# Two-layer block: pooling mixer, differential attention, gated merge, SwiGLU feed-forward

A Trainium2 kernel in Tile, and a series of changes to it. Each change is traced through the code, then its result is given.

The kernel streams weights in plan order, after the first four pieces through tag `raw`, splits pieces or their combinations into float32r high and low parts in `whi` and `wlo`, and forms each product of split operands from three matmuls accumulated in PSUM. Per layer it loops over four heads: `attention` builds queries, keys, values and scores by 128-token blocks, `merged` adds the pooled branch, and `project_out` adds the result to `res`. The feed-forward input product is a seven-product block scheme: `Quarters.put` prepares the activation combinations, and `Ffn` prepares the weight combinations and runs `first`, `second` and `rest`. A software `clock` and the heap `waiting` decide where deferred steps are traced among the products. Tile orders the engines by data dependencies and by the release of tag slots.

## The reference

~~~python
import math
import jax, jax.numpy as jnp
from jax import lax
import numpy as np
D_MODEL = 1024
BATCH = 1
SEQ = 512
DEPTH = 2
CHUNK = 64
QBLK = 128
POOL_WIDTH = D_MODEL
POOL_GROUPS = 4
POOL_GROUP = POOL_WIDTH // POOL_GROUPS
POOL_WINDOWS = (2, 4, 8, 16)
DIFF_QK_DIM = 128
DIFF_V_DIM = 2 * DIFF_QK_DIM
DIFF_HEADS = D_MODEL // DIFF_V_DIM
DIFF_QK_WIDTH = DIFF_HEADS * 2 * DIFF_QK_DIM
DIFF_V_WIDTH = DIFF_HEADS * DIFF_V_DIM
ROT_DIM = DIFF_QK_DIM // 4
ROPE_THETA = 500000.0
N_BRANCHES = 2
IN_WIDTH = POOL_WIDTH + 2 * DIFF_QK_WIDTH + DIFF_V_WIDTH + N_BRANCHES * D_MODEL
FFN_HIDDEN = -(-8 * D_MODEL // (3 * 256)) * 256
NORM_EPS = 1e-6
kernel_name = "hybrid_pool_diffattn_gated_block"
def rmsnorm(x, g):
    xf = x.astype(jnp.float32)
    y = xf * lax.rsqrt(jnp.mean(xf * xf, axis=-1, keepdims=True) + NORM_EPS)
    return (y * g.astype(jnp.float32)).astype(x.dtype)
def rotary_tables(seq, dtype):
    pos = jnp.arange(seq, dtype=jnp.float32)
    inv_freq = ROPE_THETA ** (-jnp.arange(0, ROT_DIM, 2, dtype=jnp.float32) / ROT_DIM)
    ang = pos[:, None] * inv_freq[None, :]
    return jnp.cos(ang).astype(dtype), jnp.sin(ang).astype(dtype)
def apply_partial_rotary(t, cos, sin):
    half = ROT_DIM // 2
    t1, t2, rest = t[..., :half], t[..., half:ROT_DIM], t[..., ROT_DIM:]
    return jnp.concatenate([t1 * cos - t2 * sin, t2 * cos + t1 * sin, rest], axis=-1)
def pool_mixer(u, w_pool, scale):
    b, s, _ = u.shape
    ug = u.reshape(b, s, POOL_GROUPS, POOL_GROUP)
    t_idx = jnp.arange(s, dtype=jnp.float32)[None, :, None]
    outs = []
    for gi, w in enumerate(POOL_WINDOWS):
        xg = ug[:, :, gi, :].astype(jnp.float32)
        c = jnp.cumsum(xg, axis=1)
        c_shift = jnp.pad(c, ((0, 0), (w, 0), (0, 0)))[:, :s]
        count = jnp.minimum(t_idx + 1.0, float(w))
        outs.append((c - c_shift) / count - xg)
    pooled = jnp.stack(outs, axis=2).astype(u.dtype)
    y = jnp.einsum('bsgc,gcd->bsgd', pooled, w_pool)
    return y.reshape(b, s, POOL_WIDTH) * scale
def diff_attention(q, k, v, lam):
    b, h, _, s, d = q.shape
    nblk = s // QBLK
    chunk_ids = jnp.arange(s) // CHUNK
    qb = q.reshape(b, h, 2, nblk, QBLK, d).transpose(3, 0, 1, 2, 4, 5)
    qc = chunk_ids.reshape(nblk, QBLK)
    scale = DIFF_QK_DIM ** -0.5
    neg = jnp.finfo(jnp.float32).min
    def one_block(args):
        qi, ci = args
        sc = jnp.einsum('bhcqd,bhckd->bhcqk', qi, k).astype(jnp.float32) * scale
        mask = ci[:, None] >= chunk_ids[None, :]
        p = jax.nn.softmax(jnp.where(mask, sc, neg), axis=-1)
        a = p[:, :, 0] - lam * p[:, :, 1]
        return jnp.einsum('bhqk,bhkv->bhqv', a.astype(v.dtype), v)
    out = lax.map(one_block, (qb, qc))
    return out.transpose(1, 2, 0, 3, 4).reshape(b, h, s, DIFF_V_DIM)
def setup_inputs(seed: int = 0) -> dict:
    key = jax.random.key(seed)
    ks = jax.random.split(key, 16)
    f32 = jnp.float32
    nrm = lambda k, shp, std: jax.random.normal(k, shp, f32) * std
    return {
        "x": jax.random.normal(ks[0], (BATCH, SEQ, D_MODEL), f32),
        "norm1_g": 1.0 + nrm(ks[1], (DEPTH, D_MODEL), 0.02),
        "w_in": nrm(ks[2], (DEPTH, D_MODEL, IN_WIDTH), D_MODEL ** -0.5),
        "q_norm_g": 1.0 + nrm(ks[3], (DEPTH, DIFF_QK_DIM), 0.02),
        "k_norm_g": 1.0 + nrm(ks[4], (DEPTH, DIFF_QK_DIM), 0.02),
        "lam_q1": nrm(ks[5], (DEPTH, DIFF_QK_DIM), 0.1),
        "lam_k1": nrm(ks[6], (DEPTH, DIFF_QK_DIM), 0.1),
        "lam_q2": nrm(ks[7], (DEPTH, DIFF_QK_DIM), 0.1),
        "lam_k2": nrm(ks[8], (DEPTH, DIFF_QK_DIM), 0.1),
        "subln_g": 1.0 + nrm(ks[9], (DEPTH, DIFF_V_DIM), 0.02),
        "pool_w": nrm(ks[10], (DEPTH, POOL_GROUPS, POOL_GROUP, POOL_GROUP), POOL_GROUP ** -0.5),
        "pool_scale": 1.0 + nrm(ks[11], (DEPTH, POOL_WIDTH), 0.02),
        "w_out": nrm(ks[12], (DEPTH, D_MODEL, D_MODEL), D_MODEL ** -0.5),
        "norm2_g": 1.0 + nrm(ks[13], (DEPTH, D_MODEL), 0.02),
        "w_ffn_in": nrm(ks[14], (DEPTH, D_MODEL, 2 * FFN_HIDDEN), D_MODEL ** -0.5),
        "w_ffn_out": nrm(ks[15], (DEPTH, FFN_HIDDEN, D_MODEL), FFN_HIDDEN ** -0.5),
    }
def reference(x, norm1_g, w_in, q_norm_g, k_norm_g, lam_q1, lam_k1, lam_q2, lam_k2,
              subln_g, pool_w, pool_scale, w_out, norm2_g, w_ffn_in, w_ffn_out):
    b, s, _ = x.shape
    cos, sin = rotary_tables(s, x.dtype)
    splits = np.cumsum([POOL_WIDTH, DIFF_QK_WIDTH, DIFF_QK_WIDTH, DIFF_V_WIDTH, D_MODEL]).tolist()
    for i in range(DEPTH):
        lam_init = 0.8 - 0.6 * math.exp(-0.3 * i)
        xn = rmsnorm(x, norm1_g[i])
        proj = xn @ w_in[i]
        u_pool, q, k, v, g_a, g_b = jnp.split(proj, splits, axis=-1)
        q = q.reshape(b, s, DIFF_HEADS, 2, DIFF_QK_DIM).transpose(0, 2, 3, 1, 4)
        k = k.reshape(b, s, DIFF_HEADS, 2, DIFF_QK_DIM).transpose(0, 2, 3, 1, 4)
        q = apply_partial_rotary(rmsnorm(q, q_norm_g[i]), cos, sin)
        k = apply_partial_rotary(rmsnorm(k, k_norm_g[i]), cos, sin)
        v = v.reshape(b, s, DIFF_HEADS, DIFF_V_DIM).transpose(0, 2, 1, 3)
        lam = (jnp.exp(jnp.sum(lam_q1[i].astype(jnp.float32) * lam_k1[i].astype(jnp.float32)))
               - jnp.exp(jnp.sum(lam_q2[i].astype(jnp.float32) * lam_k2[i].astype(jnp.float32)))
               + lam_init)
        o = diff_attention(q, k, v, lam)
        o = rmsnorm(o, subln_g[i]) * (1.0 - lam_init)
        attn_out = o.transpose(0, 2, 1, 3).reshape(b, s, DIFF_V_WIDTH)
        pool_out = pool_mixer(u_pool, pool_w[i], pool_scale[i])
        merged = jax.nn.sigmoid(g_a) * pool_out + jax.nn.sigmoid(g_b) * attn_out
        x = x + merged @ w_out[i]
        hn = rmsnorm(x, norm2_g[i])
        gate, up = jnp.split(hn @ w_ffn_in[i], 2, axis=-1)
        x = x + (jax.nn.silu(gate) * up) @ w_ffn_out[i]
    return x
_drawn_inputs = setup_inputs
def setup_inputs(seed=0):
    import zlib
    import numpy as np
    out = dict(_drawn_inputs(seed))
    spreads = {}
    factors = {'q_norm_g': 6.743,
     'k_norm_g': 6.864,
     'lam_k2': 4.866,
     'subln_g': 5.255,
     'pool_scale': 4.975,
     'norm2_g': 3.154}
    for name, (base, spread) in spreads.items():
        noise = np.random.default_rng([zlib.crc32(name.encode()), seed]).standard_normal(out[name].shape)
        drawn = base * np.exp(spread * noise) if base else spread * noise
        out[name] = __import__('jax').numpy.asarray(drawn.astype(out[name].dtype))
    for name, factor in factors.items():
        out[name] = (out[name] * factor).astype(out[name].dtype)
    return out
~~~

## The kernel

This version passes the check below.

~~~python
import heapq
import math
from contextlib import ExitStack
import concourse.bass as bass
import concourse.tile as tile
from concourse import mybir
from concourse.masks import make_identity
from concourse._compat import with_exitstack
F32 = mybir.dt.float32
F32R = mybir.dt.float32r
AF = mybir.ActivationFunctionType
ALU = mybir.AluOpType
AX = mybir.AxisListType
PSUM = bass.MemoryType.PSUM
P = 128
D = 1024
S = 512
L = 2
NT = S // P
KD = D // P
QK = 128
VD = 256
CHUNK = 64
ROT = 32
HALF = ROT // 2
THETA = 500000.0
FF = 2816
EPS = 1e-6
WINDOWS = (2, 4, 8, 16)
MASKED = -3.0e38
RAWS, SPLITS = 7, 6
ROUNDS = ((0, 8), (8, 16), (16, 22))
R_QG, R_LAM, R_SG = 0, 256, 768
ORDER = (3, 2, 1, 0)
HIDDEN_AT = {0: "u", 2: "m", 4: "pr", 6: "us", 8: "mj", 10: "u", 12: "m", 14: "pr", 16: "us", 18: "u", 20: "m"}
QK_WAIT, SCORE_WAIT, PROB_WAIT, AV_WAIT, NORM_WAIT, MERGE_WAIT = 20400, 33600, 25200, 11400, 15000, 15000
def weight_plan():
    plan = []
    def block(name, layer, cols, k0=0, k1=KD):
        for k in range(k0, k1, 2):
            plan.append((name, layer, k, 2, cols))
    def span(*parts):
        return [c for a, n in parts for c in range(a, a + n)]
    def qk(j):
        return span((1024 + 256 * j, 256), (2048 + 256 * j, 256))
    def vg(j):
        return span((3072 + 256 * j, 256), (5120 + 256 * j, 256))
    def ug(j):
        return span((256 * j, 256), (4096 + 256 * j, 256))
    for layer in range(L):
        def out(heads):
            for cb in range(2):
                for j in heads:
                    block("w_out", layer, span((512 * cb, 512)), 2 * j, 2 * j + 2)
        for i, j in enumerate(ORDER):
            block("w_in", layer, qk(j))
            if i >= 2:
                out(ORDER[i - 2:i - 1])
            block("w_in", layer, vg(j))
            if i:
                block("w_in", layer, ug(ORDER[i - 1]))
        block("w_in", layer, ug(ORDER[3]))
        out(ORDER[2:])
        def ffn_in(f):
            gate, up = span((P * f, 256)), span((FF + P * f, 256))
            for k, cols in ((0, gate), (0, up), (4, up), (4, gate)):
                plan.append(("w_ffn_in", layer, k, 4, cols))
        def ffn_out(f0, f1):
            for cb in range(2):
                block("w_ffn_out", layer, span((512 * cb, 512)), f0, f1)
        for r, (f0, f1) in enumerate(ROUNDS):
            for f in range(f0, f1, 2):
                ffn_in(f)
                if r and f == f0:
                    ffn_out(*ROUNDS[r - 1])
        ffn_out(*ROUNDS[-1])
    return plan
@with_exitstack
def trunk_kernel(
    ctx: ExitStack,
    tc: tile.TileContext,
    x: bass.AP,
    wts: bass.AP,
    pool_w: bass.AP,
    gains: bass.AP,
    rows: bass.AP,
    scales: bass.AP,
    tables: bass.AP,
    out: bass.AP,
):
    nc = tc.nc
    const = ctx.enter_context(tc.tile_pool(name="const", bufs=1))
    sb = ctx.enter_context(tc.tile_pool(name="sb", bufs=1))
    ps = ctx.enter_context(tc.tile_pool(name="ps", bufs=1, space=PSUM))
    def mm_ps():
        return ps.tile([P, 512], F32, name="mm", tag="mm", bufs=3)
    def s_ps():
        return ps.tile([P, 512], F32, name="sc", tag="sc", bufs=2)
    def tr_ps():
        return ps.tile([P, 512], F32, name="tr", tag="tr", bufs=2)
    oy = ps.tile([P, 2, VD], F32, name="oy", tag="oy")
    turns = [0]
    def o_ps():
        turns[0] += 1
        return oy[:, turns[0] % 2, :]
    res = [sb.tile([P, D], F32, name=f"res{t}", tag=f"res{t}") for t in range(NT)]
    ident = const.tile([P, P], F32, name="ident")
    mhalf = const.tile([P, 4], F32, name="mhalf")
    scale = const.tile([P, L * KD], F32, name="scale")
    tab = const.tile([P, 2 * NT * ROT + 4 * 16], F32, name="tab")
    cos_t = tab[:, :NT * ROT].rearrange("p (t r) -> p t r", t=NT)
    sin_t = tab[:, NT * ROT:2 * NT * ROT].rearrange("p (t r) -> p t r", t=NT)
    inv_t = tab[:, 2 * NT * ROT:].rearrange("p (j c) -> p j c", j=4)
    qkg = [const.tile([P, 2 * QK], F32, name=f"qkg{i}") for i in range(L)]
    sg = [const.tile([P, VD], F32, name=f"sg{i}") for i in range(L)]
    lams = [sb.tile([P, 2, 2, QK], F32, name="lv", tag="up", bufs=2) for i in range(L)]
    neglam = [const.tile([P, 1], F32, name=f"nl{i}") for i in range(L)]
    def spread(row):
        return row.partition_broadcast(P)
    def lambdas():
        for layer in range(L):
            lam_init = 0.8 - 0.6 * math.exp(-0.3 * layer)
            lv, nl = lams[layer], neglam[layer]
            lp = sb.tile([P, 2, QK], F32, name="lp", tag="qn", bufs=3)
            nc.vector.tensor_mul(lp, lv[:, :, 0, :], lv[:, :, 1, :])
            l2 = const.tile([P, 2], F32, name=f"l2{layer}")
            nc.vector.tensor_reduce(l2, lp, axis=AX.X, op=ALU.add)
            nc.scalar.activation(l2, l2, AF.Exp)
            nc.vector.tensor_sub(nl, l2[:, 1:2], l2[:, 0:1])
            nc.vector.tensor_scalar_add(nl, nl, -lam_init)
    plan = weight_plan()
    at = [0]
    def split(hi, lo, src):
        ins = nc.scalar.copy(hi, src)
        nc.vector.tensor_sub(lo, src, hi.bitcast(F32))
        return ins
    def split_half(hi, lo, src):
        nc.scalar.activation(hi, src, AF.Copy, scale=0.5)
        nc.vector.scalar_tensor_tensor(lo, src, 0.5, hi.bitcast(F32), op0=ALU.mult, op1=ALU.subtract)
    def piece(raw=None):
        i = at[0]
        at[0] += 1
        if raw is None:
            raw = sb.tile([P, 2, 512], F32, name="raw", tag="raw", bufs=RAWS)
        nc.sync.dma_start(raw.rearrange("p a b -> p (a b)"), wts[i])
        hi = sb.tile([P, 2, 512], F32R, name="whi", tag="whi", bufs=SPLITS)
        lo = sb.tile([P, 2, 512], F32R, name="wlo", tag="wlo", bufs=SPLITS)
        split(hi, lo, raw)
        return [(hi[:, a, :], lo[:, a, :]) for a in range(2)]
    def loaded():
        i = at[0]
        at[0] += 1
        raw = sb.tile([P, 4, VD], F32, name="raw", tag="raw", bufs=RAWS)
        nc.sync.dma_start(raw.rearrange("p a b -> p (a b)"), wts[i])
        return i, raw
    def parts(src, piece_no=None):
        hi = sb.tile([P, 4, VD], F32R, name="whi", tag="whi", bufs=SPLITS)
        lo = sb.tile([P, 4, VD], F32R, name="wlo", tag="wlo", bufs=SPLITS)
        if piece_no is None:
            split(hi, lo, src)
        else:
            nc.scalar.copy(hi, src)
            nc.scalar.activation(lo, src, AF.Copy, scale=-1.0)
            nc.gpsimd.dma_start(lo.rearrange("p a b -> p (a b)"), wts[piece_no], accum_op=ALU.add)
        return hi, lo
    def wblock(n):
        return [pair for _ in range(n // 2) for pair in piece()]
    clock = [0]
    waiting = []
    count = [0]
    running = [False]
    def later(delay, what):
        heapq.heappush(waiting, (clock[0] + delay, count[0], what))
        count[0] += 1
    def run_due(done=None):
        if running[0]:
            return
        running[0] = True
        while waiting and (waiting[0][0] <= clock[0] if done is None else not done()):
            heapq.heappop(waiting)[2]()
        running[0] = False
        assert done is None or done()
    def product(acc, pairs):
        n = len(pairs)
        for i, ((ah, al), (bh, bl)) in enumerate(pairs):
            run_due()
            nc.tensor.matmul(acc, lhsT=ah, rhs=bh, start=i == 0, stop=False)
            nc.tensor.matmul(acc, lhsT=ah, rhs=bl, start=False, stop=False)
            nc.tensor.matmul(acc, lhsT=al, rhs=bh, start=False, stop=i == n - 1)
            clock[0] += 3 * acc.shape[-1]
    def pair_product(acc, a, b, start):
        for i in range(2):
            for k in range(4):
                run_due()
                ah, al = (x[:, k, i * P:(i + 1) * P] for x in a)
                bh, bl = (x[:, k, :] for x in b)
                nc.tensor.matmul(acc[:, i, :], lhsT=ah, rhs=bh, start=start and not i and not k, stop=False,
                                 skip_group_check=True)
                nc.tensor.matmul(acc[:, i, :], lhsT=ah, rhs=bl, start=False, stop=False, skip_group_check=True)
                nc.tensor.matmul(acc[:, i, :], lhsT=al, rhs=bh, start=False, stop=i == 1 and k == 3, skip_group_check=True)
                clock[0] += 3 * acc.shape[-1]
    def transpose(dst, src):
        nc.tensor.transpose(dst, src, ident)
        clock[0] += 2 * P
    def rsqrt_mean(ss, n, width, times=(1.0,)):
        r = sb.tile([P, width], F32, name="r", tag="r", bufs=4)
        part = width // len(times)
        for i, f in enumerate(times):
            cs = slice(i * part, (i + 1) * part)
            nc.vector.tensor_scalar(r[:, cs], ss[:, cs], 1.0 / (n * f * f), EPS / (f * f), op0=ALU.mult, op1=ALU.add)
        nc.gpsimd.tensor_tensor(r, r, mhalf[:, :width], op=ALU.pow)
        return r
    def small(name, width=1):
        return sb.tile([P, width], F32, name=name, tag=name, bufs=4)
    ready = set()
    def need(*keys):
        run_due(lambda: all(k in ready for k in keys))
    def gain_row(i):
        g = [sb.tile([P, 512], F32, name="g", tag="tb", bufs=2) for _ in range(2)]
        for h in range(2):
            nc.sync.dma_start(g[h], spread(gains[i][h * 512:(h + 1) * 512]))
        return g
    def normed(key, t, xh, xl, g, into=None):
        xs = sb.tile([P, D], F32, name="xs", tag="mj", bufs=2)
        ss = small("ss")
        nc.scalar.activation(xs, res[t], AF.Square, accum_out=ss)
        r = rsqrt_mean(ss, D, 1)
        for half in range(2):
            cs = slice(half * 512, (half + 1) * 512)
            scaled = nc.vector.scalar_tensor_tensor(xs[:, cs], res[t][:, cs], r, g[half], op0=ALU.mult, op1=ALU.mult)
        def turn():
            tvs = []
            for half in range(2):
                tp = tr_ps()
                for i in range(4):
                    k = half * 4 + i
                    transpose(tp[:, i * P:(i + 1) * P], xs[:, k * P:(k + 1) * P])
                tv = tp.rearrange("p (k c) -> p k c", k=4)
                tvs.append(tv)
                if into is None:
                    ks = slice(half * 4, half * 4 + 4)
                    copied = split(xh[:, ks, t * P:(t + 1) * P], xl[:, ks, t * P:(t + 1) * P], tv)
            if into is not None:
                copied = into(t, tvs)
            ready.add((key, t))
            return copied
        if key == "x0" and not t:
            return scaled, turn
        later(NORM_WAIT, turn)
    class Quarters:
        def __init__(self):
            four = [sb.tile([P, 4, 4, VD], F32R, name="xq" + p, tag="x" + p) for p in "hl"]
            two = [sb.tile([P, 2, 4, VD], F32R, name="xr" + p, tag="qk", bufs=2) for p in "hl"]
            one = [sb.tile([P, 4, VD], F32R, name="xt" + p, tag="v", bufs=2) for p in "hl"]
            self.b11, self.b21, self.b22, self.t1 = ([x[:, i] for x in four] for i in range(4))
            self.t2, self.t3 = ([x[:, i] for x in two] for i in range(2))
            self.t4 = one
            self.raw = {}
        def put(self, t, tvs):
            cs = slice(t % 2 * P, (t % 2 + 1) * P)
            def out(to, src):
                return split(to[0][:, :, cs], to[1][:, :, cs], src)
            if t < 2:
                for half, to in ((0, self.b11), (1, self.b21)):
                    raw = sb.tile([P, 4, P], F32, name="xw", tag=f"pr{half}", bufs=2)
                    nc.scalar.copy(raw, tvs[half])
                    self.raw[t, half] = raw
                    last = out(to, raw)
                return last
            r11, r21 = self.raw[t - 2, 0], self.raw[t - 2, 1]
            def temp(tag, bufs):
                return sb.tile([P, 4, P], F32, name="xd", tag=tag, bufs=bufs)
            t1, t2, t3, t4 = temp("qn", 3), temp("qn", 3), temp("ta", 2), temp("ta", 2)
            nc.vector.tensor_sub(t1, tvs[0], r11)
            nc.vector.tensor_sub(t2, tvs[1], t1)
            out(self.t2, t2)
            out(self.t1, t1)
            b22 = temp("qn", 3)
            nc.scalar.copy(b22, tvs[1])
            nc.vector.tensor_sub(t3, b22, tvs[0])
            out(self.b22, b22)
            out(self.t3, t3)
            nc.vector.tensor_sub(t4, r21, t2)
            return out(self.t4, t4)
    def new_xT():
        xh = sb.tile([P, KD, S], F32R, name="xh", tag="xh")
        xl = sb.tile([P, KD, S], F32R, name="xl", tag="xl")
        return xh, xl
    def pair(name, tag, n):
        return [sb.tile([P, n, S], F32R, name=name + part, tag=tag, bufs=2) for part in "hl"]
    def rotate(qn, t):
        ca = cos_t[:, t, :].unsqueeze(1).broadcast_to([P, 4, ROT])
        m1 = sb.tile([P, 4, ROT], F32, name="m1", tag="m1", bufs=2)
        m2 = sb.tile([P, 4, ROT], F32, name="m2", tag="m2", bufs=2)
        nc.vector.tensor_mul(m1, qn[:, :, :ROT], ca)
        for a in range(2):
            sa = sin_t[:, t, a * HALF:(a + 1) * HALF].unsqueeze(1).broadcast_to([P, 4, HALF])
            b = (1 - a) * HALF
            nc.vector.tensor_mul(m2[:, :, a * HALF:(a + 1) * HALF], qn[:, :, b:b + HALF], sa)
        nc.vector.tensor_add(qn[:, :, :ROT], m1, m2)
    def token(t):
        return slice(t * P, (t + 1) * P)
    nc.scalar.dma_start(res[0], x[token(0), :])
    ones = const.tile([1, P], F32, name="ones")
    row = sb.tile([1, D], F32, name="row", tag="raw", bufs=RAWS)
    nc.sync.dma_start(row, gains[0:1])
    make_identity(nc, ident)
    nc.gpsimd.memset(mhalf, -0.5)
    nc.vector.memset(ones, 1.0)
    g = [s_ps(), s_ps()]
    for h in range(2):
        nc.tensor.matmul(g[h], lhsT=ones, rhs=row[:, h * 512:(h + 1) * 512], start=True, stop=True)
    xh, xl = new_xT()
    scaled, turn0 = normed("x0", 0, xh, xl, g)
    raws = [sb.tile([P, 4, 512], F32, name="raw4", tag="qk", bufs=2) for _ in range(2)]
    raws = [raws[i // 2][:, i % 2 * 2:(i % 2 + 1) * 2, :] for i in range(4)]
    with tc.issue_after(scaled.ins):
        first = piece(raws[0])
    with tc.issue_after(turn0().ins):
        for i in range(1, 4):
            first += piece(raws[i])
            if i >= 2:
                nc.sync.dma_start(res[i - 1], x[token(i - 1), :])
                normed("x0", i - 1, xh, xl, g)
        nc.sync.dma_start(res[3], x[token(3), :])
        normed("x0", 3, xh, xl, g)
    nc.sync.dma_start(tab, tables)
    nc.sync.dma_start(scale, scales)
    for i in range(L):
        nc.sync.dma_start(qkg[i], spread(rows[i][R_QG:R_QG + 2 * QK]))
        nc.sync.dma_start(sg[i], spread(rows[i][R_SG:R_SG + VD]))
        nc.sync.dma_start(lams[i].rearrange("p a b c -> p (a b c)"), spread(rows[i][R_LAM:R_LAM + 4 * QK]))
    for layer in range(L):
        lam_init = 0.8 - 0.6 * math.exp(-0.3 * layer)
        def x_tok(t):
            return [(xh[:, k, token(t)], xl[:, k, token(t)]) for k in range(KD)]
        def x_all(t0=0, t1=NT):
            return [(xh[:, k, t0 * P:t1 * P], xl[:, k, t0 * P:t1 * P]) for k in range(KD)]
        def cut(pairs, c0, c1):
            return [(h[:, c0:c1], l[:, c0:c1]) for h, l in pairs]
        def attention(j, before, then):
            if before is not None:
                need(*((layer, before, "s", t) for t in range(NT)))
            qh, ql = pair("q", "qk", 4)
            mj = sb.tile([P, 2, S], F32, name="mj", tag="mj", bufs=2)
            def v_at(v, t):
                return v[:, t // 2, t % 2 * VD:(t % 2 + 1) * VD]
            def turn(t, qn):
                tp = tr_ps()
                for h in range(4):
                    transpose(tp[:, h * P:(h + 1) * P], qn[:, h, :])
                split(qh[:, :, token(t)], ql[:, :, token(t)], tp.rearrange("p (h c) -> p h c", h=4))
                later(SCORE_WAIT, lambda: scores(t))
            def scores(t):
                width = (t + 1) * P
                prob = []
                st = small("st", 2)
                mx = small("mx", 2)
                for c in range(2):
                    sc = s_ps()
                    product(sc[:, :width], [(
                        (qh[:, c, token(t)], ql[:, c, token(t)]), (qh[:, 2 + c, :width], ql[:, 2 + c, :width]))])
                    nc.vector.memset(sc[:CHUNK, width - CHUNK:width], MASKED)
                    nc.vector.tensor_reduce(mx[:, c:c + 1], sc[:, :width], axis=AX.X, op=ALU.max, negate=True)
                    pr = sb.tile([P, S], F32, name="pr", tag=f"pr{c}", bufs=2)
                    nc.scalar.activation(pr[:, :width], sc[:, :width], AF.Exp, bias=mx[:, c:c + 1], accum_out=st[:, c:c + 1])
                    prob.append(pr[:, :width])
                rc = small("rc", 2)
                nc.vector.reciprocal(rc, st)
                nc.vector.tensor_mul(rc[:, 1:2], rc[:, 1:2], neglam[layer])
                nc.vector.tensor_scalar_mul(prob[1], prob[1], rc[:, 1:2])
                nc.vector.scalar_tensor_tensor(prob[0], prob[0], rc[:, 0:1], prob[1], op0=ALU.mult, op1=ALU.add)
                later(PROB_WAIT, lambda: turn_prob(t, prob[0]))
                ready.add((layer, j, "s", t))
            def turn_prob(t, pr):
                tp = tr_ps()
                for k in range(t + 1):
                    transpose(tp[:, token(k)], pr[:, token(k)])
                ah = sb.tile([P, S], F32R, name="ah", tag="ah")
                al = sb.tile([P, S], F32R, name="al", tag="al")
                width = (t + 1) * P
                split(ah[:, :width], al[:, :width], tp[:, :width])
                later(AV_WAIT, lambda: weighted(t, ah, al))
            def weighted(t, ah, al):
                if (layer, j, "v", t) not in ready:
                    later(2400, lambda: weighted(t, ah, al))
                    return
                o = o_ps()
                product(o, [((ah[:, token(k)], al[:, token(k)]), (v_at(vh, k), v_at(vl, k))) for k in range(t + 1)])
                ss = small("sso")
                m = sb.tile([P, VD], F32, name="mt", tag="mt", bufs=3)
                nc.scalar.activation(m, o, AF.Square, accum_out=ss)
                r = rsqrt_mean(ss, VD, 1, (1.0 - lam_init,))
                nc.vector.scalar_tensor_tensor(m, o, r, sg[layer], op0=ALU.mult, op1=ALU.mult)
                nc.vector.scalar_tensor_tensor(m, tb[t // 2][:, t % 2, :], 1.0, m, op0=ALU.add, op1=ALU.mult)
                ready.add((layer, j, "o", t))
                later(MERGE_WAIT, lambda: turn_out(t, m))
            def turn_out(t, m):
                tp = tr_ps()
                for a in range(2):
                    transpose(tp[:, a * P:(a + 1) * P], m[:, a * P:(a + 1) * P])
                nc.scalar.copy(mj[:, :, token(t)], tp[:, :VD].rearrange("p (a c) -> p a c", a=2))
                ready.add((layer, j, "mj", t))
            w = wblock(KD) if layer or j != ORDER[0] else first
            for t in range(NT):
                need((f"x{layer}", t))
                acc = mm_ps()
                product(acc, list(zip(x_tok(t), w)))
                qn = sb.tile([P, 4, QK], F32, name="qn", tag="qn", bufs=3)
                ss = small("ss4", 4)
                for h in range(4):
                    nc.scalar.activation(qn[:, h, :], acc[:, h * QK:(h + 1) * QK], AF.Square, accum_out=ss[:, h:h + 1])
                r = rsqrt_mean(ss, QK, 4, (QK ** -0.5, 1.0))
                for h in range(4):
                    g = qkg[layer][:, h // 2 * QK:(h // 2 + 1) * QK]
                    nc.vector.scalar_tensor_tensor(
                        qn[:, h, :], acc[:, h * QK:(h + 1) * QK], r[:, h:h + 1], g, op0=ALU.mult, op1=ALU.mult)
                rotate(qn, t)
                later(QK_WAIT, lambda t=t, qn=qn: turn(t, qn))
                if not t and then is not None:
                    then()
            if before is not None:
                need(*((layer, before, "o", t) for t in range(NT)))
            vh, vl = pair("v", "v", 2)
            tb = [sb.tile([P, 2, VD], F32, name="tb", tag="tb", bufs=2) for _ in range(2)]
            w = wblock(KD)
            if not layer and j == ORDER[0]:
                lambdas()
            for t in range(NT):
                acc = mm_ps()
                product(acc, list(zip(x_tok(t), w)))
                split(v_at(vh, t), v_at(vl, t), acc[:, :VD])
                nc.scalar.activation(tb[t // 2][:, t % 2, :], acc[:, VD:], AF.Tanh, scale=0.5)
                ready.add((layer, j, "v", t))
            return mj
        def pool_weights(j):
            raw = sb.tile([P, 2, VD], F32, name="pwr", tag="raw", bufs=RAWS)
            nc.scalar.dma_start(raw.rearrange("p a b -> p (a b)"), pool_w[layer, j])
            hi = sb.tile([P, 2, VD], F32R, name="pwh", tag="pwh")
            lo = sb.tile([P, 2, VD], F32R, name="pwl", tag="pwl")
            split(hi, lo, raw)
            return [(hi[:, a, :], lo[:, a, :]) for a in range(2)]
        def windowed(j, c, acc, uh, ul):
            window = WINDOWS[j]
            up = sb.tile([P, 16 + S], F32, name="up", tag="up", bufs=2)
            nc.vector.memset(up[:, :16], 0.0)
            nc.scalar.copy(up[:, 16:], acc)
            prev, step, n = up, 1, 0
            while step < window:
                cur = sb.tile([P, 16 + S], F32, name="us", tag="us", bufs=2)
                nc.vector.memset(cur[:, :16], 0.0)
                nc.vector.tensor_add(cur[:, 16:], prev[:, 16:], prev[:, 16 - step:16 + S - step])
                prev, step, n = cur, step * 2, n + 1
            head = sb.tile([P, 16], F32, name="head", tag="head", bufs=2)
            nc.vector.tensor_mul(head, prev[:, 16:32], inv_t[:, j, :])
            nc.vector.scalar_tensor_tensor(
                prev[:, 32:], prev[:, 32:], 1.0 / window, up[:, 32:], op0=ALU.mult, op1=ALU.subtract)
            nc.vector.tensor_sub(prev[:, 16:32], head, up[:, 16:32])
            split(uh[:, c, :], ul[:, c, :], prev[:, 16:])
        def merged(j, mj, mh, ml):
            w = wblock(KD)
            pw = pool_weights(j)
            uh, ul = pair("u", "u", 2)
            for c in range(2):
                acc = mm_ps()
                product(acc, list(zip(cut(w, c * P, (c + 1) * P), x_all())))
                windowed(j, c, acc, uh, ul)
            gates = []
            for c in range(2):
                acc = mm_ps()
                product(acc, list(zip(cut(w, VD + c * P, VD + (c + 1) * P), x_all())))
                ta = sb.tile([P, S], F32, name="ta", tag="ta", bufs=2)
                nc.scalar.activation(ta, acc, AF.Tanh, scale=0.5)
                gates.append(ta)
            need(*((layer, j, "mj", t) for t in range(NT)))
            for c in range(2):
                y = mm_ps()
                product(y, list(zip(cut(pw, c * P, (c + 1) * P), [(uh[:, a, :], ul[:, a, :]) for a in range(2)])))
                ta = gates[c]
                k = KD * layer + 2 * j + c
                nc.vector.scalar_tensor_tensor(ta, ta, 1.0, y, op0=ALU.add, op1=ALU.mult)
                nc.vector.scalar_tensor_tensor(ta, ta, scale[:, k:k + 1], mj[:, c, :], op0=ALU.mult, op1=ALU.add)
                split_half(mh[:, c, :], ml[:, c, :], ta)
        def add_out(pairs, t, cb, parts=1, store=False):
            n = 512 // parts
            for i in range(parts):
                here = mm_ps()[:, :n]
                product(here, [(a, (b[0][:, i * n:(i + 1) * n], b[1][:, i * n:(i + 1) * n])) for a, b in pairs])
                cs = slice(cb * 512 + i * n, cb * 512 + (i + 1) * n)
                nc.vector.tensor_add(res[t][:, cs], here, res[t][:, cs])
                if store:
                    nc.sync.dma_start(out[token(t), cs], res[t][:, cs])
        quarters = []
        def project_out(heads, last):
            w = [wblock(2 * len(heads)) for cb in range(2)]
            if last:
                quarters.append(Quarters())
                g = gain_row(2 * layer + 1)
            for t in range(NT):
                for cb in range(2):
                    add_out([((ms[j][0][:, a, token(t)], ms[j][1][:, a, token(t)]), w[cb][2 * i + a])
                             for i, j in enumerate(heads) for a in range(2)], t, cb)
                if last:
                    normed(f"h{layer}", t, None, None, g, quarters[-1].put)
        ms, mjs = {}, {}
        def mix(i):
            j = ORDER[i]
            if i == 2:
                need(*((layer, ORDER[3], "s", t) for t in range(NT)))
                ms[j] = pair("m", "qk", 4)
            else:
                ms[j] = pair("m", "m", 2)
            merged(j, mjs[j], *ms[j])
        for i, j in enumerate(ORDER):
            then = (lambda: project_out(ORDER[i - 2:i - 1], False)) if i >= 2 else None
            mjs[j] = attention(j, ORDER[i - 1] if i else None, then)
            if i:
                mix(i - 1)
        mix(3)
        project_out(ORDER[2:], True)
        hidden = {}
        def swiglu(to, h, gate, up):
            th = sb.tile([P, 2, VD], F32, name="th", tag="tb", bufs=2)
            nc.scalar.activation(th, gate, AF.Tanh, scale=0.5)
            nc.vector.scalar_tensor_tensor(th, th, 1.0, gate, op0=ALU.add, op1=ALU.mult)
            nc.vector.scalar_tensor_tensor(th, th, 0.5, up, op0=ALU.mult, op1=ALU.mult)
            cs = slice(h * VD, (h + 1) * VD)
            for i in range(2):
                split(to[i][0][:, cs], to[i][1][:, cs], th[:, i, :])
        def hidden_pair(f0):
            tag = HIDDEN_AT[f0]
            if tag in ("u", "m", "mj"):
                hh, hl = (sb.tile([P, 2, S], F32R, name="f" + part, tag=tag, bufs=2) for part in "hl")
                return [(hh[:, i, :], hl[:, i, :]) for i in range(2)]
            tags = (("pr0", 2), ("pr1", 2)) if tag == "pr" else (("up", 2), ("us", 2))
            out = []
            for tg, bufs in tags:
                out.append([sb.tile([P, S], F32R, name="f" + part, tag=tg, bufs=bufs) for part in "hl"])
            return out
        class Ffn:
            def __init__(self, f0):
                q = quarters[-1]
                n11, r11 = loaded()
                _, r21 = loaded()
                n22, r22 = loaded()
                n12, r12 = loaded()
                self.f0 = f0
                s1 = sb.tile([P, 4, VD], F32, name="ws", tag="raw", bufs=RAWS)
                a11 = parts(r11, n11)
                a12 = None if f0 else parts(r12, n12)
                nc.vector.tensor_add(s1, r21, r22)
                nc.vector.tensor_sub(r21, r11, r21)
                nc.vector.tensor_sub(r11, s1, r11)
                s2 = parts(r11)
                s1 = parts(s1)
                a12 = a12 or parts(r12, n12)
                nc.vector.tensor_sub(r12, r12, r11)
                s3 = parts(r21)
                s4 = parts(r12)
                a22 = parts(r22, n22)
                self.pairs = {1: (a11, q.b11), 2: (a12, q.b21), 3: (s4, q.b22), 4: (a22, q.t4), 5: (s1, q.t1), 6: (s2, q.t2),
                              7: (s3, q.t3)}
                self.to = hidden_pair(f0)
                for i in range(2):
                    hidden[f0 + i] = self.to[i]
            def temp(self, tag, bufs=1):
                return sb.tile([P, 2, VD], F32, name="c" + tag, tag=tag, bufs=bufs)
            def p(self, n, acc, start=True):
                pair_product(acc, *self.pairs[n], start)
            def first(self):
                self.a = s_ps().rearrange("p (i c) -> p i c", i=2)
                self.p(1, self.a)
                self.x1 = self.temp("qn", 3)
                nc.scalar.copy(self.x1, self.a)
            def second(self):
                self.p(2, self.a, False)
            def rest(self, second=False):
                b, c = (mm_ps().rearrange("p (i c) -> p i c", i=2) for _ in range(2))
                self.p(6, b)
                x2 = self.temp("qn", 3)
                nc.vector.tensor_add(x2, b, self.x1)
                self.p(5, c)
                p5 = self.temp("ah")
                nc.scalar.copy(p5, c)
                if second:
                    self.second()
                self.p(7, b, False)
                x3 = self.temp("ta", 2)
                nc.vector.tensor_add(x3, b, self.x1)
                self.p(3, c, False)
                c22 = self.temp("pwl")
                nc.vector.tensor_add(c22, x3, p5)
                c12 = self.temp("al")
                nc.vector.tensor_add(c12, c, x2)
                swiglu(self.to, 1, c12, c22)
                d = tr_ps().rearrange("p (i c) -> p i c", i=2)
                self.p(4, d)
                c21 = self.temp("pwh")
                nc.vector.tensor_add(c21, d, x3)
                swiglu(self.to, 0, self.a, c21)
        def ffn_in(f0):
            x = Ffn(f0)
            if f0:
                x.first()
                x.rest(True)
            else:
                need(*((f"h{layer}", t) for t in range(2)))
                x.first()
                x.second()
                need(*((f"h{layer}", t) for t in range(2, 4)))
                x.rest()
        def ffn_out(f0, f1, last):
            nonlocal xh, xl
            for cb in range(2):
                w = wblock(f1 - f0)
                if last and cb and layer + 1 < L:
                    xh, xl = new_xT()
                    g = gain_row(2 * layer + 2)
                for t in range(NT):
                    end = last and layer == L - 1
                    add_out([((hidden[f][0][:, token(t)], hidden[f][1][:, token(t)]), w[f - f0]) for f in range(f0, f1)],
                            t, cb, 2 if end and cb and t == NT - 1 else 1, end)
                    if last and cb and not end:
                        normed(f"x{layer + 1}", t, xh, xl, g)
        for r, (f0, f1) in enumerate(ROUNDS):
            for f in range(f0, f1, 2):
                ffn_in(f)
                if r and f == f0:
                    ffn_out(*ROUNDS[r - 1], False)
        ffn_out(*ROUNDS[-1], True)
    assert at[0] == len(plan) and not waiting
def constants():
    import numpy as np
    f = np.float32
    pos = np.arange(S, dtype=f)
    inv_freq = np.power(f(THETA), -np.arange(0, ROT, 2, dtype=f) / f(ROT)).astype(f)
    ang = pos[:, None] * inv_freq[None, :]
    cos, sin = np.cos(ang).astype(f), np.sin(ang).astype(f)
    def by_token(a):
        return a.reshape(NT, P, ROT).transpose(1, 0, 2).reshape(P, NT * ROT)
    a = by_token(np.concatenate([cos, cos], 1))
    b = by_token(np.concatenate([-sin, sin], 1))
    c = np.stack([f(1) / np.minimum(np.arange(16, dtype=f) + f(1), f(w)) for w in WINDOWS])
    c = np.broadcast_to(c.reshape(1, -1), (P, 64))
    return np.ascontiguousarray(np.concatenate([a, b, c], 1).astype(f))
def kernel(**inputs):
    import numpy as np
    import concourse.bacc as bacc
    from concourse.bass_utils import run_bass_kernel_spmd
    given = {k: np.asarray(v) for k, v in inputs.items()}
    plan = weight_plan()
    wts = np.empty((len(plan), P, 2, 512), np.float32)
    for i, (name, layer, k, n, cols) in enumerate(plan):
        part = given[name][layer][k * P:(k + n) * P, cols]
        wts[i] = part.reshape(n, P, len(cols)).transpose(1, 0, 2).reshape(P, 2, 512)
    pool_w = given["pool_w"].reshape(L, 4, 2, P, VD).transpose(0, 1, 3, 2, 4)
    gains = np.stack([given["norm1_g"], given["norm2_g"]], 1).reshape(L * 2, D)
    rows = np.concatenate(
        [given[n] for n in ("q_norm_g", "k_norm_g", "lam_q1", "lam_k1", "lam_q2", "lam_k2", "subln_g")], 1)
    arrays = {
        "in_x": given["x"].reshape(S, D),
        "in_wts": wts.reshape(len(plan), P, 1024),
        "in_pool_w": pool_w.reshape(L, 4, P, 2 * VD),
        "in_gains": gains,
        "in_rows": rows,
        "in_scales": given["pool_scale"].reshape(L * KD, P).T,
        "in_tables": constants(),
    }
    arrays = {k: np.ascontiguousarray(v) for k, v in arrays.items()}
    nc = bacc.Bacc("TRN2", target_bir_lowering=False, num_devices=1, dynamic_dma_scratch_size=1024)
    args = [nc.dram_tensor(k, v.shape, mybir.dt.from_np(v.dtype), kind="ExternalInput").ap() for k, v in arrays.items()]
    args.append(nc.dram_tensor("out_0", (S, D), F32, kind="ExternalOutput").ap())
    with tile.TileContext(nc) as tc:
        trunk_kernel(tc, *args)
    r = run_bass_kernel_spmd(nc, [arrays], core_ids=[0])
    return r.results[0]["out_0"].reshape(1, S, D)
~~~

## The check

Each version is built for the chip and then run in the instruction-level simulator with its race detector on. The run must end, and the outputs must be finite and agree with the reference within bounds. A version can fail by a data race (a PSUM bank conflict among them), a semaphore race, a deadlock, NaN or inf, wrong values, a read of memory that it has not written, or a refusal by the build. The simulator fills memory that was never written with NaN and refuses most reads of bytes that still belong to an earlier tile. Tile gives a tile its slot at its first write; tiles of one tag take their slots in the order in which the code first writes them, while other ready work may be reordered; a deadlock over slots is found when the kernel is built.

## Change 1, to the kernel above

~~~diff
--- before.py
+++ after.py
@@ -547,13 +547,12 @@
                 self.f0 = f0
                 s1 = sb.tile([P, 4, VD], F32, name="ws", tag="raw", bufs=RAWS)
                 a11 = parts(r11, n11)
-                a12 = None if f0 else parts(r12, n12)
                 nc.vector.tensor_add(s1, r21, r22)
                 nc.vector.tensor_sub(r21, r11, r21)
                 nc.vector.tensor_sub(r11, s1, r11)
                 s2 = parts(r11)
                 s1 = parts(s1)
-                a12 = a12 or parts(r12, n12)
+                a12 = parts(r12, n12)
                 nc.vector.tensor_sub(r12, r12, r11)
                 s3 = parts(r21)
                 s4 = parts(r12)
@@ -599,16 +598,20 @@
                 nc.vector.tensor_add(c21, d, x3)
                 swiglu(self.to, 0, self.a, c21)
         def ffn_in(f0):
-            x = Ffn(f0)
-            if f0:
+            if f0 == 0:
+                firsts = [Ffn(0), Ffn(2)]
+                need(*((f"h{layer}", t) for t in range(2)))
+                for x in firsts:
+                    x.first()
+                for x in firsts:
+                    x.second()
+                need(*((f"h{layer}", t) for t in range(2, 4)))
+                for x in firsts:
+                    x.rest()
+            elif f0 > 2:
+                x = Ffn(f0)
                 x.first()
                 x.rest(True)
-            else:
-                need(*((f"h{layer}", t) for t in range(2)))
-                x.first()
-                x.second()
-                need(*((f"h{layer}", t) for t in range(2, 4)))
-                x.rest()
         def ffn_out(f0, f1, last):
             nonlocal xh, xl
             for cb in range(2):
~~~

The change drops the early split into `a12` and makes `ffn_in(0)` build `Ffn(0)` and `Ffn(2)` together, running their `first`, `second` and `rest` calls interleaved. Two things are to be checked: whether the `whi` and `wlo` slots can serve both objects' `parts` calls in code order, and whether tag `qn` can serve the temporaries of `Quarters.put` while both `x1` tiles are live.

Each `Ffn` writes seven pairs in the order a11, s2, s1, a12, s3, s4, a22, and `whi` and `wlo` have `SPLITS` = 6 slots. In Ffn(0), `first` frees a11 for a22, and `second`, which may run early, frees a12 for a11 of Ffn(2). That object's `first` then frees a slot for its s2. Its s1 finds all six held: s2, s1, s3, s4 and a22 of Ffn(0), read only by `rest`, and its own s2. Everything now hangs on `rest` of Ffn(0).

Tag `qn` has three slots. Token 3's `turn` is queued 15000 ahead by the last `normed` call. Two `first` calls count 6144 each and token 2's transposes 2048, 14336 together, so `put` for token 3 follows both `x1` copies. The `x1` tiles hold two slots and `t1` the third. `nc.vector.tensor_sub(t2, tvs[1], t1)` needs another slot and itself keeps `t1` held.

The `x1` of Ffn(0) is freed after `nc.vector.tensor_add(x3, b, self.x1)`, which follows `self.p(6, b)`. That product reads all 256 columns of `q.t2`, half of them written from token 3's `t2`. The circle is closed, and Ffn(2)'s `x1` waits on the same columns.

Verdict: it deadlocks.

Result: the version deadlocked.

~~~text
DeadlockException: Deadlock detected!
Tile raw_4206 (needed by I-4207, InstDMACopy from kernel.py::154) is waiting for a slot of tag 'raw' (without tag= or offset=, a tile's tag is its name) of pool 'sb' (bufs=7); all of that tag's slots are held by raw_3692, raw_3694, raw_3696, raw_3698, raw_4202, raw_4204, ws_3700.
Tile whi_3713 (needed by I-3715, InstTensorCopy from kernel.py::134) is waiting for a slot of tag 'whi' (without tag= or offset=, a tile's tag is its name) of pool 'sb' (bufs=6); all of that tag's slots are held by whi_3663, whi_3667, whi_3677, whi_3681, whi_3685, whi_3709.
Tile xd_3836 (needed by I-3840, InstTensorTensor from kernel.py::275) is waiting for a slot of tag 'qn' of pool 'sb' (bufs=3); all of that tag's slots are held by cqn_3793, cqn_3820, xd_3835.
[cut]
~~~

## Change 2, to the kernel above

~~~diff
--- before.py
+++ after.py
@@ -301,7 +301,7 @@
     def token(t):
         return slice(t * P, (t + 1) * P)
     nc.scalar.dma_start(res[0], x[token(0), :])
-    ones = const.tile([1, P], F32, name="ones")
+    ones = sb.tile([1, P], F32, name="ones", tag="mt", bufs=3)
     row = sb.tile([1, D], F32, name="row", tag="raw", bufs=RAWS)
     nc.sync.dma_start(row, gains[0:1])
     make_identity(nc, ident)
~~~

The change moves the one-partition tile `ones` from the `const` pool to tag `mt` of `sb`, which the `m` tiles of `weighted` use with three buffers. Two things are to be checked: whether both gain matmuls finish reading `ones` before an `m` tile takes its slot, and whether `nc.vector.memset(ones, 1.0)` covers every byte of the `mt` slot that those matmuls read.

The accessors of `ones` are `nc.vector.memset(ones, 1.0)` and two matmuls that write `g[0]` and `g[1]`. The `mt` slot is released when all three are done. The first `m` is written by `nc.scalar.activation(m, o, AF.Square, accum_out=ss)`. Its `o` descends through probabilities, scores and queries from `xh` of token 0, which is transposed from `xs`. Both halves of `xs` are computed from `g[half]`. So the first `m` cannot be written until both matmuls have delivered, and `ones` has no later reader. Both declarations name `bufs=3`, and the slot size is set by `m` at 1024 bytes, so the 512 bytes of `ones` fit.

The memset covers the whole `[1, P]` tile: 128 values on partition 0. As `lhsT` the matmuls read exactly those 128 values, contracted over one partition against `row[:, h * 512:(h + 1) * 512]`. The other 512 bytes and the other 127 partitions of the slot are never read through `ones`. Each `m` is fully written, 128 by 256, before a line reads it.

Verdict: it passes the check.

Result: the version passed the check.

## Change 3, to the kernel above

~~~diff
--- before.py
+++ after.py
@@ -553,7 +553,7 @@
                 nc.vector.tensor_sub(r11, s1, r11)
                 s2 = parts(r11)
                 s1 = parts(s1)
-                a12 = a12 or parts(r12, n12)
+                a12 = parts(r12, n12)
                 nc.vector.tensor_sub(r12, r12, r11)
                 s3 = parts(r21)
                 s4 = parts(r12)
@@ -599,16 +599,20 @@
                 nc.vector.tensor_add(c21, d, x3)
                 swiglu(self.to, 0, self.a, c21)
         def ffn_in(f0):
-            x = Ffn(f0)
-            if f0:
+            if f0 == 0:
+                firsts = [Ffn(0), Ffn(2)]
+                need(*((f"h{layer}", t) for t in range(2)))
+                for x in firsts:
+                    x.first()
+                for x in firsts:
+                    x.second()
+                need(*((f"h{layer}", t) for t in range(2, 4)))
+                for x in firsts:
+                    x.rest()
+            elif f0 > 2:
+                x = Ffn(f0)
                 x.first()
                 x.rest(True)
-            else:
-                need(*((f"h{layer}", t) for t in range(2)))
-                x.first()
-                x.second()
-                need(*((f"h{layer}", t) for t in range(2, 4)))
-                x.rest()
         def ffn_out(f0, f1, last):
             nonlocal xh, xl
             for cb in range(2):
~~~

The change calls `parts(r12, n12)` unconditionally at the second place, keeping the early call for `f0 == 0`, and makes `ffn_in(0)` run `Ffn(0)` and `Ffn(2)` interleaved. Two things are to be checked: whether the `whi` and `wlo` slots of the replaced `a12` are released for later splits, and whether `qn` can hold both `x1` tiles and the temporaries of `Quarters.put`.

For `f0 == 0` the early `parts(r12, n12)` fills one pair through two scalar instructions and one accumulating DMA. The second call rebinds `a12`, and `self.pairs` keeps only the new pair. The first therefore has no reader, and its slots come free after these writes. Seven pairs of Ffn(0) remain for six slots. Its `first` and `second` free two, which pass to a22 and to a11 of Ffn(2). That a11's slot goes on to s2 of Ffn(2), and the next split waits for `rest` of Ffn(0), the only reader of the other five.

That `rest` depends on `qn`, three slots. `normed` queues token 3's `turn` 15000 ahead; two `first` calls and token 2's transposes advance the clock 6144 + 6144 + 2048 = 14336. Both `x1` copies thus precede token 3's `put`. They and `t1` fill the tag.

`t2` must be written by a line that also reads `t1`, so `t1` cannot leave. Each `x1` leaves after its object's `x3`, behind `self.p(6, b)`, which reads `q.t2`, and token 3's half of `q.t2` comes from the waiting `t2`. Nothing can move.

Verdict: it deadlocks.

Result: the version deadlocked.

~~~text
DeadlockException: Deadlock detected!
Tile raw_4211 (needed by I-4212, InstDMACopy from kernel.py::154) is waiting for a slot of tag 'raw' (without tag= or offset=, a tile's tag is its name) of pool 'sb' (bufs=7); all of that tag's slots are held by raw_3697, raw_3699, raw_3701, raw_3703, raw_4207, raw_4209, ws_3705.
Tile whi_3718 (needed by I-3720, InstTensorCopy from kernel.py::134) is waiting for a slot of tag 'whi' (without tag= or offset=, a tile's tag is its name) of pool 'sb' (bufs=6); all of that tag's slots are held by whi_3668, whi_3672, whi_3682, whi_3686, whi_3690, whi_3714.
Tile xd_3841 (needed by I-3845, InstTensorTensor from kernel.py::275) is waiting for a slot of tag 'qn' of pool 'sb' (bufs=3); all of that tag's slots are held by cqn_3798, cqn_3825, xd_3840.
[cut]
~~~

## Change 4, to the kernel above

~~~diff
--- before.py
+++ after.py
@@ -270,12 +270,12 @@
             r11, r21 = self.raw[t - 2, 0], self.raw[t - 2, 1]
             def temp(tag, bufs):
                 return sb.tile([P, 4, P], F32, name="xd", tag=tag, bufs=bufs)
-            t1, t2, t3, t4 = temp("qn", 3), temp("qn", 3), temp("ta", 2), temp("ta", 2)
+            t1, t2, t3, t4 = temp("us", 2), temp("us", 2), temp("ta", 2), temp("ta", 2)
             nc.vector.tensor_sub(t1, tvs[0], r11)
             nc.vector.tensor_sub(t2, tvs[1], t1)
             out(self.t2, t2)
             out(self.t1, t1)
-            b22 = temp("qn", 3)
+            b22 = temp("up", 2)
             nc.scalar.copy(b22, tvs[1])
             nc.vector.tensor_sub(t3, b22, tvs[0])
             out(self.b22, b22)
~~~

The change moves the `Quarters.put` temporaries `t1` and `t2` from tag `qn` to `us`, and `b22` from `qn` to `up`. Two things are to be checked: whether the `us` and `up` slots are released by `windowed` before `put` and by `put` before `hidden_pair` tiles are written, and whether two `us` buffers suffice for `t1` and `t2` across consecutive calls.

`windowed` finishes with an `up` tile at `nc.vector.tensor_sub(prev[:, 16:32], head, up[:, 16:32])` and with a `us` tile at its `split`. All its calls for the layer end with `mix(3)`, before `project_out(ORDER[2:], True)` queues any `put`, and none needs a `put` value of that layer. The temporaries are 2048 bytes and these slots are 2112. `hidden_pair` takes both tags first at `f0 == 6`, and `swiglu` writes those tiles in that object's `rest`. `need` in `ffn_in(0)` has by then traced tokens 2 and 3. The last readers of `t1`, `t2` and `b22` all lie inside `put`, so the slots come free without any hidden tile.

Within one call `t1` and `t2` fill both `us` slots. `t1` ends with `out(self.t1, t1)` and `t2` with `nc.vector.tensor_sub(t4, r21, t2)`. That last line needs a `ta` slot; the `merged` gates left both after `split_half`, and `t3` and `t4` take one each. Token 3's `t1` and `t2` then follow token 2's in turn, and nothing in token 2's call waits on token 3's `put`. Each call's single `b22` has two `up` slots to use.

Verdict: it passes the check.

Result: the version passed the check.

## Change 5, to the kernel above

~~~diff
--- before.py
+++ after.py
@@ -547,13 +547,12 @@
                 self.f0 = f0
                 s1 = sb.tile([P, 4, VD], F32, name="ws", tag="raw", bufs=RAWS)
                 a11 = parts(r11, n11)
-                a12 = None if f0 else parts(r12, n12)
                 nc.vector.tensor_add(s1, r21, r22)
                 nc.vector.tensor_sub(r21, r11, r21)
                 nc.vector.tensor_sub(r11, s1, r11)
                 s2 = parts(r11)
                 s1 = parts(s1)
-                a12 = a12 or parts(r12, n12)
+                a12 = parts(r12, n12)
                 nc.vector.tensor_sub(r12, r12, r11)
                 s3 = parts(r21)
                 s4 = parts(r12)
~~~

The change removes the early split into `a12` for `f0 == 0`, so every `Ffn` splits `r12` after `s2` and `s1`. Two things are to be checked: whether `a12` still takes its values from `r12` before `tensor_sub(r12, r12, r11)` overwrites it, and whether the new order of first writes in `whi` and `wlo` lets `first` and `second` release slots for the remaining splits.

`parts(r12, n12)` reads `r12` twice, in `nc.scalar.copy(hi, src)` and in the activation with `scale=-1.0`. Its accumulating DMA reads `wts[piece_no]` in DRAM. Between the load of `r12` and this call the vector lines write `s1`, `r21`, `r11` and the `lo` parts of the splits, not `r12`. `nc.vector.tensor_sub(r12, r12, r11)` stands after the call, and Tile makes that write wait for both scalar reads. So `a12` is the split of the loaded block.

The first writes now run a11, s2, s1, a12, s3, s4, a22 over `SPLITS` = 6 slots. The first six need nothing from Ffn(0)'s own products; earlier weights in those slots are freed by the products of `merged` and `project_out`. `first` needs a11 and `q.b11`, and `second` needs a12 and `q.b21`. Both activation quarters come from tokens 0 and 1, which `need` has traced. Both weight pairs are among the first six, so `first` runs and frees a11 for a22. `rest` then has s2, s1, s3, s4 and a22. In `qn` one `x1` leaves two slots for `t1` and `t2` of `put`, and `b22` follows `t1`.

Verdict: it passes the check.

Result: the version passed the check.
